# A change to a kernel

A Trainium2 kernel in Tile. Each change is traced through the code before it is run; then its result is given, and at the end why.

## The inputs

From the reference program:

~~~python
D_MODEL = 1024
BATCH = 1
SEQ = 256
DEPTH = 2
N_MIXERS = 2
N_ATTN_LAYERS = (DEPTH + 1) // 2
N_HGRN_LAYERS = DEPTH // 2
ATT_HEADS = 16
ATT_HEAD_DIM = 64
ATT_KV_HEADS = 2
Q_LORA_RANK = 256
IDX_HEADS = 8
IDX_DIM = 128
INDEX_TOPK = 256
Q_BLOCK = 128
ATT_KV_DIM = ATT_KV_HEADS * ATT_HEAD_DIM
ATT_IN_DIM = Q_LORA_RANK + 2 * ATT_KV_DIM + IDX_DIM + IDX_HEADS
HGRN_EXPAND = 128
HGRN_HEADS = D_MODEL // HGRN_EXPAND
HGRN_F_DIM = HGRN_HEADS * HGRN_EXPAND
HGRN_V_DIM = D_MODEL // HGRN_HEADS
HGRN_CHUNK = 64
HGRN_IN_DIM = 2 * HGRN_F_DIM + D_MODEL + D_MODEL
D_FF = -(-8 * D_MODEL // (3 * 256)) * 256
ROPE_THETA = 500000.0
ATT_ROT_DIM = ATT_HEAD_DIM // 4
IDX_ROT_DIM = IDX_DIM // 4
DEEPNORM_ALPHA = (2 * DEPTH) ** 0.25
DEEPNORM_BETA = (8 * DEPTH) ** -0.25
LN_EPS = 1e-5
RMS_EPS = 1e-6
DEPTH_2 = 1
CHUNK = 64
GLA_HEADS = 4
GLA_DK = 128
GLA_DV = 256
GLA_LOWRANK = 16
GLA_GATE_TEMP = 16.0
MLA_HEADS = 8
MLA_Q_LORA = 384
MLA_KV_LORA = 256
MLA_NOPE = 128
def setup_inputs(seed=0):
    out = dict(first_inputs(seed))
    for name, value in second_inputs(seed + 1).items():
        if name != "x":
            out[name + "_2"] = value
    return out
def setup_inputs(seed=0):
    import zlib
    import numpy as np
    out = dict(_drawn_inputs(seed))
    spreads = {}
    factors = {'att_g_cq': 7.5,
     'att_g_ik': 7.673,
     'att_b_ik': 8.0,
     'hgrn_g_norm': 7.647,
     'gla_norm_2': 27.536,
     'q_norm_2': 8.0,
     'kv_norm_2': 8.0,
     'b_gate_2': 8.0,
     'post_mix_norm_2': 3.307,
     'pre_ffn_norm_2': 3.423,
     'post_ffn_norm_2': 17.106,
     'b_a2_2': 3.976}
    for name, (base, spread) in spreads.items():
        noise = np.random.default_rng([zlib.crc32(name.encode()), seed]).standard_normal(out[name].shape)
        drawn = base * np.exp(spread * noise) if base else spread * noise
        out[name] = __import__('jax').numpy.asarray(drawn.astype(out[name].dtype))
    for name, factor in factors.items():
        out[name] = (out[name] * factor).astype(out[name].dtype)
    return out
~~~

## The kernel

This version passes the check below. Parts that the changes do not touch are left out, as marked.

~~~python
import contextlib
import math
import numpy as np
import concourse.bass as bass
from concourse import mybir
F32 = mybir.dt.float32
F32R = mybir.dt.float32r
BF16 = mybir.dt.bfloat16
I32 = mybir.dt.int32
U32 = mybir.dt.uint32
AF = mybir.ActivationFunctionType
ALU = mybir.AluOpType
AX = mybir.AxisListType
P = 128
D = 1024
DFF = 2816
ALPHA = 4.0 ** 0.25
LN_EPS = 1e-5
RMS_EPS = 1e-6
# ... lines 20 to 37 left out
def _consts():
# ... lines 39 to 47 left out
    for l in range(7):
# ... lines 49 to 51 left out
        lev.append(np.where(late, (r >= mid) & (r <= t), (r > t) & (r < mid)))
        if l:
            msk.append(((r % 64 // (2 * h) == t // (2 * h)) & ((r % (2 * h)) < h))[:, :64][:, late[0, :64]])
    lev.append(r <= t)
# ... lines 56 to 65 left out
    off, cols = {}, 0
    for k, v in c.items():
        off[k] = (cols, v.shape[1])
        cols += v.shape[1]
    return np.ascontiguousarray(np.concatenate(list(c.values()), 1).astype(np.float32)), off
CONSTS, OFF = _consts()
class Net:
    def __init__(self, tc, ins, consts, out, ctx):
        self.tc, self.nc, self.ins, self.consts, self.out = tc, tc.nc, ins, consts, out
        pool = lambda name, bufs, **kw: ctx.enter_context(tc.tile_pool(name=name, bufs=bufs, **kw))
        self.cp = pool("cp", 1)
        self.sb = {k: pool(k, n) for k, n in BUFS.items()}
        ps = bass.MemoryType.PSUM
# ... lines 79 to 91 stand in the diff
                    i, last[i.engine].name,
                    mybir.DependencyInfo(mybir.DependencyClass.NoSync, mybir.DependencyReason.DATA), reason="later",
                )
    def tile(self, tag, shape, dt, name):
        return self.sb[tag].tile(list(shape), dt, tag=tag, name=name)
    def w4(self, shape=(P, D), dt=F32, name="w4"):
        return self.tile("w4", shape, dt, name)
    def g4(self, shape=(P, D), dt=F32, name="g4"):
        return self.tile("g4", shape, dt, name)
    def w2(self, s, shape=(P, 512), dt=F32, name="w2"):
        return self.tile("w2a" if s == 0 else "w2b", shape, dt, name)
    def w1(self, s, shape=(P, 256), dt=F32, name="w1"):
        return self.tile("w1a" if s == 0 else "w1b", shape, dt, name)
    def sm(self, s, n=8, dt=F32, name="sm"):
        return self.tile("sma" if s == 0 else "smb", (P, n), dt, name)
    def xt(self, name="xt"):
        return self.tile("xt", (P, 8, P), F32R, name)
    def bank(self, tag, shape=(P, 512), name=None):
        tag = BANKS.get(tag, tag)
        return self.ps[tag].tile(list(shape), F32, tag=tag, name=name or tag)
    def const(self, key, rows=P):
        o, n = OFF[key]
        return self.consts[0:rows, o : o + n]
    def load(self, tile, src, queue=None):
# ... lines 116 to 124 left out
    def row(self, src, tile, queue=None):
        n = src.shape[0]
        return self.load(tile[:, :n], src[None, :].to_broadcast([P, n]), queue)
    def halves(self, hi, lo, src, eng=None):
        self.nc.scalar.activation(hi, src, AF.Copy)
        if eng is None:
            self.nc.vector.tensor_sub(lo, src, hi.bitcast(F32))
            return
        for i in range(0, src.shape[-1], PIECE):
            c = slice(i, min(i + PIECE, src.shape[-1]))
            eng.tensor_sub(lo[:, c], src[:, c], hi[:, c].bitcast(F32))
    def unit(self, view, src, n, key=None):
        raw = self.tile("raw", (P, 1024), F32, "raw")
        hi = self.tile("rhi", (P, 1024), F32R, "rhi")
        lo = self.tile("rlo", (P, 1024), F32R, "rlo")
        self.nc.sync.dma_start(view(raw), src)
        self.halves(hi[:, :n], lo[:, :n], raw[:, :n], self.nc.gpsimd if key in ON_POOL else None)
        return hi, lo
    def group(self, w, c0, cn, K, key=None, k=0):
        KT = K // P
        step = max(1, 1024 // cn)
        res = []
        for k0 in range(k, KT, step):
            kt = min(step, KT - k0)
            hi, lo = self.unit(
                lambda raw: raw[:, : kt * cn].rearrange("p (k n) -> p k n", k=kt),
                w[k0 * P : (k0 + kt) * P, c0 : c0 + cn].rearrange("(k p) n -> p k n", p=P),
                kt * cn, key,
            )
# ... lines 154 to 159 stand in the diff
        mm(out, xh, wl, start=False, stop=False)
        mm(out, xl, wh, start=False, stop=stop)
    def proj(self, out, X, grp, sl=slice(None)):
        n = len(grp)
        for i, (k, wh, wl) in enumerate(grp):
            self.mm3(out, X[0][:, k, :], X[1][:, k, :], wh[:, sl], wl[:, sl], i == 0, i == n - 1)
    def copy(self, out, in_, site):
        if site in ON_ACT:
            self.nc.scalar.activation(out, in_, AF.Copy)
        else:
            self.nc.vector.tensor_copy(out, in_)
    def scaled(self, out, in_, scale, site):
        if site in ON_ACT:
            self.nc.scalar.activation(out, in_, AF.Copy, scale=scale)
        else:
            self.nc.vector.tensor_scalar(out, in_, scale, None, ALU.mult)
    def blocksT(self, blocks, tag="t"):
        tp = self.bank(tag, (P, 4, P))
        for j, b in enumerate(blocks):
            self.nc.tensor.transpose(tp[:, j, :], b, self.ident)
        return tp[:, : len(blocks), :]
    def cols(self, src, a, n):
        return [src[:, (a + j) * P : (a + j + 1) * P] for j in range(n)]
    def splitT(self, src, hi, lo, nb, tag="t"):
        for a in range(0, nb, 4):
            m = min(4, nb - a)
            self.halves(hi[:, a : a + m, :], lo[:, a : a + m, :], self.blocksT(self.cols(src, a, m), tag))
    def newT(self, src, tag="t"):
# ... lines 188 to 193 stand in the diff
        return r
    def rstd(self, s, src, n, eps):
        self.nc.vector.tensor_scalar(src, src, eps, None, ALU.add)
        return self.root(s, src, n)
    def meanvar(self, s, views):
        st = self.sm(s, 12, name="st")
        for i, v in enumerate(views):
            self.nc.vector.bn_stats(st[:, 6 * i : 6 * i + 6], v)
        mv = self.sm(s, 2, name="mv")
        self.nc.vector.bn_aggr(mv, st[:, : 6 * len(views)])
        return mv
    def meansq(self, src, dst, junk, n):
        self.nc.scalar.activation(junk[:, : src.shape[-1]], src, AF.Square, scale=n ** -0.5, accum_out=dst)
    def ln_residual(self, t, ys, g, b):
        nc, X = self.nc, self.X[t]
        for n in range(2):
            h = X[:, n * 512 : (n + 1) * 512]
            nc.vector.scalar_tensor_tensor(h, h, ALPHA, ys[n], ALU.mult, ALU.add)
        mv = self.meanvar(t, [X[:, 0:512], X[:, 512:1024]])
        r = self.rstd(t, mv[:, 1:2], 1, LN_EPS)
        for n in range(2):
            c = slice(n * 512, (n + 1) * 512)
            nc.vector.scalar_tensor_tensor(X[:, c], X[:, c], mv[:, 0:1], g[:, c], ALU.subtract, ALU.mult)
            nc.vector.scalar_tensor_tensor(X[:, c], X[:, c], r, b[:, c], ALU.mult, ALU.add)
    def ln_rows(self, l, i):
        return [self.row(self.ins[k][l, i], self.w4(name=k)) for k in ("ln_g", "ln_b")]
    def norm_heads(self, s, o, heads, d, dst):
        nc = self.nc
        sq = self.w2(s, (P, heads, d), name="sq")
        nc.scalar.activation(sq, o, AF.Square, scale=d ** -0.5)
        ss = self.sm(s, heads, name="ss")
        nc.vector.tensor_reduce(ss, sq, AX.X, ALU.add)
        r = self.rstd(s, ss, heads, RMS_EPS)
        nc.vector.tensor_tensor(
            dst.rearrange("p (h d) -> p h d", h=heads), o, r[:, :heads, None].to_broadcast([P, heads, d]), ALU.mult
        )
    def tables(self, s, o, n, eng):
        nc = self.nc
        pf = self.sm(s, 2, name="pos")
# ... lines 233 to 236 left out
        for t in range(2):
            eng.tensor_scalar(ang[:, t * n : (t + 1) * n], self.inv[:, o : o + n], pf[:, t : t + 1], None, ALU.mult)
        M = 12582912.0
        def rnd(dst, src, c):
            eng.tensor_scalar(dst, src, c, M, ALU.mult, ALU.add)
            eng.tensor_scalar(dst, dst, -M, None, ALU.add)
        def take(src, k, piece):
            if eng is nc.vector:
                eng.scalar_tensor_tensor(r, k, -piece, src, ALU.mult, ALU.add)
                return
            eng.tensor_scalar(tmp, k, piece, None, ALU.mult)
            eng.tensor_tensor(r, src, tmp, ALU.subtract)
        def pieces(value, bits, count):
            res = []
            for _ in range(count):
                e = math.floor(math.log2(value)) - bits + 1
                x = math.floor(value / 2.0 ** e) * 2.0 ** e
                res.append(x)
                value -= x
            return res
        big, small = pieces(math.pi * 4096, 6, 6), pieces(math.pi, 10, 4)
        rnd(k1, ang, 1.0 / (math.pi * 4096))
        src = ang
# ... lines 260 to 263 left out
        src = ang
# ... lines 265 to 269 left out
        eng.tensor_scalar(a, a, 2.0, None, ALU.mult)
        eng.tensor_tensor(a, a, k0, ALU.subtract)
        eng.tensor_tensor(a, a, a, ALU.mult)
        eng.tensor_scalar(a, a, -2.0, 1.0, ALU.mult, ALU.add)
        def finish():
            nc.scalar.activation(s, r, AF.Sin)
            nc.scalar.activation(tmp, r, AF.Sin, scale=0.5)
            eng.tensor_tensor(tmp, tmp, tmp, ALU.mult)
            eng.tensor_scalar(tmp, tmp, -2.0, 1.0, ALU.mult, ALU.add)
            three = lambda x: x.rearrange("p (t n) -> p t n", t=2)
            eng.tensor_tensor(self.cos[:, :, o : o + n], three(tmp), three(a), ALU.mult)
            eng.tensor_tensor(self.sin[:, :, 1, o : o + n], three(s), three(a), ALU.mult)
            eng.tensor_scalar(self.sin[:, :, 0, o : o + n], self.sin[:, :, 1, o : o + n], -1.0, None, ALU.mult)
        return finish
    def rope(self, t, x, heads, half, off, site):
# ... lines 285 to 288 left out
        new = self.w1 if n <= 256 else self.w2
        m1, m2 = (new(t, (P, n), name=k).rearrange("p (h s e) -> p h s e", h=heads, s=2) for k in ("m1", "m2"))
        c = self.cos[:, t, off : off + half]
        s = self.sin[:, t, :, off : off + half]
        e1, e2, e3 = (nc.gpsimd if site + k in ON_POOL else nc.vector for k in "abc")
        e1.tensor_tensor(m1, v, c[:, None, None, :].to_broadcast(sh), ALU.mult)
        e2.tensor_tensor(m2, v[:, :, ::-1, :], s[:, None, :, :].to_broadcast(sh), ALU.mult)
        e3.tensor_tensor(v, m1, m2, ALU.add)
    def setup(self):
# ... lines 298 to 306 stand in the diff
        self.cos = self.cp.tile([P, 2, n], F32, name="cos")
        self.sin = self.cp.tile([P, 2, 2, n], F32, name="sin")
        both = self.load(self.cp.tile([P, P + n], F32, name="ident"), self.consts[:, 0 : P + n], nc.scalar)
        self.ident, self.inv = both[:, :P], both[:, P:]
        self.posi = [self.cp.tile([P, 2], I32, name=f"pos{i}") for i in range(2)]
        for i, (pos, q) in enumerate(((ins["positions"], nc.scalar), (ins["positions_2"], nc.gpsimd))):
            self.load(self.posi[i], pos.rearrange("o (t p) -> p (o t)", p=P), q)
        self.nhalf = self.cp.tile([P, 8], F32, name="nhalf")
# ... lines 315 to 317 left out
        nc.scalar.activation(self.sm(0, 1, name="sin"), self.one, AF.Sin)
        self.negI = self.cp.tile([P, P], BF16, name="negI")
        nc.vector.tensor_scalar(self.negI, self.ident, NEG, None, ALU.mult)
    def turner(self, dst, src=None):
        def turn(t):
            dst[t] = self.newT(self.X[t] if src is None else src[t])
        return turn
    def dsa(self, dst):
        nc, ins = self.nc, self.ins
        w_in, w_uq, w_iq, w_o = (ins[k][0] for k in ("att_w_in", "att_w_uq", "att_w_iq", "att_w_o"))
        gv = self.row(ins["vec_a"], self.w4(name="vec_a"))
        gcq, gik, bik = gv[:, 0:256], gv[:, 256:384], gv[:, 384:512]
        cmask = self.load(self.w4((P, 256), name="cmask"), self.const("cmask"))
# ... lines 331 to 337 stand in the diff
            a = self.bank("dA%d" % t)
            self.proj(a[:, :384], XT[t], w["A"])
# ... lines 340 to 352 stand in the diff
            nc.vector.tensor_copy(kd[:, :, ::3, :], k[:, :, None, :].to_broadcast([P, 2, 2, 64]))
            tp = self.blocksT(self.cols(kd.rearrange("p g s d -> p (g s d)"), 0, 4), T[t])
            self.copy(kT[:, :, :, t * P : (t + 1) * P], tp.rearrange("p (g e) d -> p g e d", g=2), "d_kT")
        def inB(t):
# ... lines 357 to 363 stand in the diff
            nc.vector.tensor_scalar(wi[t], a[:, 256:264], 8 ** -0.5 * 128 ** -0.5, None, ALU.mult)
            ki = self.w1(t, (P, P), name="ki")
            nc.vector.scalar_tensor_tensor(ki, a[:, 128:256], mv[:, 0:1], gik, ALU.subtract, ALU.mult)
            nc.vector.scalar_tensor_tensor(ki, ki, r, bik, ALU.mult, ALU.add)
            self.rope(t, ki[:, None, :], 1, 16, 8, "rx%d" % t)
# ... lines 369 to 376 stand in the diff
        def score(t, n):
            nk = (t + 1) * P
            sc = keep[t][:, 128:384]
            prev = sc if n else cmask[:, 256 - nk :]
            per = 512 // nk
            qiT = self.w2(t, (P, 4, P), name="qiT")
            up(t, n, w["iq"], 1.0, 4, 16, 8, qiT, "ri")
            for h0 in range(0, 4, per):
                a = self.bank("dS%d" % t, (P, per, nk))
                for j in range(per):
                    nc.tensor.matmul(a[:, j, :], qiT[:, h0 + j, :], kiT[:, :nk], start=True, stop=True)
                rl = self.w2(t, (P, per, nk), name="rl")
# ... lines 389 to 392 left out
                for j in range(per):
                    h = 4 * n + h0 + j
                    nc.vector.scalar_tensor_tensor(
                        sc[:, :nk], rl[:, j, :], wi[t][:, h : h + 1], prev[:, :nk], ALU.mult, ALU.add
                    )
                    prev = sc
        def pick(t):
            nk = (t + 1) * P
# ... lines 401 to 403 left out
            for _ in range(8):
                m8 = self.sm(t, 8, name="m8")
                nc.vector.max(m8, src[:, :nk])
                nc.vector.match_replace(work[:, :nk], m8, src[:, :nk], -FMAX)
                src = work
            out = keep[t][:, 384:512].bitcast(BF16)
            nc.vector.tensor_tensor(out[:, :nk], work[:, :nk], sc[:, :nk], ALU.is_ge)
        def query(t, n):
            if n == 0:
                qT[t] = self.w4((P, 8, P), name="qT")
            up(t, n, w["uq"], 0.125, 8, 8, 0, qT[t][:, 4 * n : 4 * n + 4, :], "rq")
        def attend(t, g):
            nk = (t + 1) * P
            per = 512 // nk
# ... lines 418 to 446 stand in the diff
            elif key == "A2":
                w["A"] += self.group(w_in, 0, 384, D, "dsa_A2", 4)
# ... lines 449 to 455 stand in the diff
            if s == 0:
                w["r"] = self.tables(0, 0, 24, nc.vector)
            else:
# ... lines 459 to 478 stand in the diff
        p = self.w2(s, (P, per, nk), name="p")
        for j in range(per):
            nc.scalar.activation(p[:, j, :], L[:, j, :], AF.Exp, bias=nm[:, j : j + 1], accum_out=ss[:, j : j + 1])
# ... lines 482 to 490 stand in the diff
        at = [sum(CHUNKS[:i]) for i in range(len(CHUNKS))]
        last = len(CHUNKS) - 1
        groups, sil, hT = {}, {}, {}
        def group(key, ci, w, *args):
            if (key, ci) not in groups:
                groups[key, ci] = self.group(w, *args)
            return groups[key, ci]
        def first(ci, t):
            cn = CHUNKS[ci]
            a = self.bank("a")
            self.proj(a[:, :cn], HT[t], group("g", ci, wg, at[ci], cn, D))
            sil[ci, t] = self.w2(t, name="sil")
            nc.scalar.activation(sil[ci, t][:, :cn], a[:, :cn], AF.Silu)
        def second(ci, t):
            cn = CHUNKS[ci]
            a = self.bank("a")
            self.proj(a[:, :cn], HT[t], group("u", ci, wu, at[ci], cn, D))
            nc.vector.tensor_mul(sil[ci, t][:, :cn], a[:, :cn], sil[ci, t][:, :cn])
        def turned(ci, t):
            h = hT[ci, t] = (self.w2(t, (P, 4, P), F32R, name="hth"), self.w2(t, (P, 4, P), F32R, name="htl"))
            self.splitT(sil[ci, t], h[0], h[1], CHUNKS[ci] // P)
        def down(ci, t, part):
            cn = CHUNKS[ci]
            grp = group("d", ci, wd[at[ci] : at[ci] + cn, :], 0, 1024, cn)
            half = len(grp) // 2
            for k, wh, wl in grp if ci == last else grp[part * half : part * half + half]:
                for n in (part,) if ci == last else range(2):
                    c = slice(n * 512, (n + 1) * 512)
                    self.mm3(
                        Y[t][n], hT[ci, t][0][:, k, :], hT[ci, t][1][:, k, :], wh[:, c], wl[:, c],
# ... lines 521 to 527 stand in the diff
            middle = [m + x for m, x in zip(middle, ASIDE)]
        self.run(
            " ".join([(HEAD0, HEAD1, HEAD2)[i], *middle, (TAIL0, TAIL1, TAIL2)[i]]),
            {"g": first, "u": second, "h": turned, "d": down, "n": lambda t: finish(t, Y[t]), "z": turn, "x": beside},
        )
    def ffn_ln(self, i, HT, dst, aside=None, scale=None):
        ins = self.ins
        g, b = self.ln_rows(i, 1)
        def finish(t, y):
            self.ln_residual(t, y, g, b)
            if scale is not None:
                src[t] = self.rms_scaled(t, scale)
        src = None if scale is None else [None, None]
        turn = self.turner(dst, src)
        self.ffn(i, HT, ins["ffn_w_gate"][i], ins["ffn_w_up"][i], ins["ffn_w_down"][i], finish, turn, aside)
    def hgrn_bound(self):
        nc, ins = self.nc, self.ins
        lg = [self.w2(0, (8, P), name="lg") for _ in range(2)]
        for i in range(2):
            self.load(lg[i], ins["hgrn_lb_logits"][i].rearrange("(a b) -> a b", b=P))
        mx = self.w2(0, (8, P), name="mx")
# ... lines 549 to 559 left out
    def hgrn_consts(self):
        nc, ins, mx = self.nc, self.ins, self.bound
        stage = [self.w4(name="stage") for _ in range(3)]
        sel = self.load(stage[0][0:8, :], self.const("sel", 8)).rearrange("p (a b) -> p a b", a=8)
        lb = self.w4(name="lb")
        for n in range(2):
            tp = self.bank("t", (P, 4, P))
            for j in range(4):
                nc.tensor.matmul(tp[:, j, :], sel[:, n * 4 + j, :], mx, start=True, stop=True)
            c = slice(n * 512, (n + 1) * 512)
            self.copy(lb[:, c], tp.rearrange("p a b -> p (a b)"), "h_lb")
        lev = self.w4(dt=F32R, name="lev")
        nc.vector.tensor_copy(lev, self.load(stage[1], self.const("lev")))
        msk = self.w1(1, (P, 6, 32), mybir.dt.uint8, name="msk")
        o, n = OFF["msk"]
        both = self.load(stage[2][:, : n + P + 64], self.consts[:, o : o + n + P + 64])
# ... lines 576 to 582 left out
    def hgrn(self, XT, dst):
        nc, ins = self.nc, self.ins
        w_in, w_o = ins["hgrn_w_in"][0], ins["hgrn_w_o"][0]
        lb, lev, msk, suf, id64, gn = self.hgrn_held
        fg, q, v, sg, qT, kT, lf, dg = ([None, None] for _ in range(8))
        def evac(kind, t, n, a):
            c = slice(n * 512, (n + 1) * 512)
# ... lines 590 to 597 left out
            else:
                nc.scalar.activation(o, a, AF.Sigmoid)
                u = self.w2(t, name="u")
                nc.vector.scalar_tensor_tensor(u, o, 1.0, lb[:, c], ALU.subtract, ALU.mult)
                nc.vector.scalar_tensor_tensor(o, o, 2.0 ** -64, u, ALU.max, ALU.subtract)
        def logs(t):
            lf[t] = (self.tile("rhi", (P, D), F32R, "lfh"), self.tile("rlo", (P, D), F32R, "lfl"))
            for n in range(2):
                c = slice(n * 512, (n + 1) * 512)
                x = self.w2(t, name="lf")
                nc.scalar.activation(x, fg[t][:, c], AF.Ln)
                self.halves(lf[t][0][:, c], lf[t][1][:, c], x)
                nc.vector.tensor_scalar(fg[t][:, c], fg[t][:, c], -1.0, 1.0, ALU.mult, ALU.add)
        def turned(t):
            dg[t] = self.sm(t, 8, name="dg")
            qT[t], kT[t] = self.w4((P, 8, P), name="qT"), self.w4((P, 8, P), name="kT")
            for n in range(2):
                c, b = slice(n * 512, (n + 1) * 512), slice(4 * n, 4 * n + 4)
                qk = self.w2(t, (P, 4, P), name="qk")
                nc.gpsimd.tensor_tensor(qk.rearrange("p h d -> p (h d)"), q[t][:, c], fg[t][:, c], ALU.mult)
                nc.vector.tensor_reduce(dg[t][:, b], qk, AX.X, ALU.add)
                self.copy(qT[t][:, b, :], self.blocksT(self.cols(q[t], 4 * n, 4), "hT"), "h_qT")
                self.copy(kT[t][:, b, :], self.blocksT(self.cols(fg[t], 4 * n, 4), "hT"), "h_kT")
        S = [None]
        def state():
            S[0] = self.w4((P, 8, P), name="S")
            for n in range(2):
                c = slice(n * 512, (n + 1) * 512)
                a = self.bank("hE")
                nc.tensor.matmul(a, suf, lf[0][0][:, c], start=True, stop=False)
                nc.tensor.matmul(a, suf, lf[0][1][:, c], start=False, stop=True)
                e = self.w2(0, name="e")
                nc.scalar.activation(e, a, AF.Exp)
                nc.vector.tensor_mul(e, e, fg[0][:, c])
                a = self.bank("hS", (P, 4, P))
# ... lines 633 to 639 left out
        def pair(t, i):
            hs = slice(2 * i, 2 * i + 2)
# ... lines 642 to 645 left out
            eng.tensor_tensor(
                b, id64[:, None, :].to_broadcast([P, 2, 64]),
                dg[t][:, hs].rearrange("p (j o) -> p j o", o=1).to_broadcast([P, 2, 64]), ALU.mult,
            )
            for l0 in range(0, 7 + t, 2):
                m = min(2, 7 + t - l0)
                x = self.bank("hx%d" % (l0 // 2), (P, 2, 2, P), name="lx")
                rhs = lev[:, l0 * P : (l0 + m) * P].rearrange("p (l n) -> p l n", l=m)
                for j in range(2):
                    c = slice((2 * i + j) * P, (2 * i + j + 1) * P)
                    nc.tensor.matmul(x[:, j, :m, :], lf[t][0][:, c], rhs, start=True, stop=False)
                    nc.tensor.matmul(x[:, j, :m, :], lf[t][1][:, c], rhs, start=False, stop=True)
                e = self.w2(l0 // 2 % 2, (P, 2, 2, P), name="e")
                nc.scalar.activation(e[:, :, :m, :], x[:, :, :m, :], AF.Exp)
                for l in range(l0, l0 + m):
                    y = e[:, :, l - l0, :]
                    if l == 7:
                        nc.vector.tensor_mul(y, y, qT[t][:, hs, :])
                        continue
                    nc.vector.tensor_mul(part(y, l, 1), part(y, l, 1), part(qT[t][:, hs, :], l, 1))
                    eng = nc.gpsimd if "h_k%d" % l in ON_POOL else nc.vector
                    eng.tensor_tensor(part(y, l, 0), part(y, l, 0), part(kT[t][:, hs, :], l, 0), ALU.mult)
                lv = self.bank("hv%d" % (l0 // 2), (P, 2, 2, 64), name="lv")
# ... lines 669 to 680 left out
                for l in range(max(l0, 1), min(l0 + m, 7)):
                    m3 = msk[:, l - 1, :].rearrange("p (b e) -> p b e", e=64 >> l)
                    nc.vector.copy_predicated(
                        part(b, l, 1), m3[:, None, :, :].to_broadcast([P, 2] + list(m3.shape[1:])),
# ... lines 685 to 688 left out
            if i % 2 == 0:
                self.ho = self.bank("ho", (P, 4, P), name="o")
# ... lines 691 to 698 left out
        groups, ys, rows, OT = {}, ([], []), [], [None, None]
        at = {"f0": 1024, "f1": 1536, "q0": 0, "q1": 512, "i0": 2048, "i1": 2560, "g0": 3072, "g1": 3584}
        def project(key, t):
            if key not in groups:
                groups[key] = self.group(w_in, at[key], 512, D, "hgrn_" + key)
            a = self.bank("hP")
            self.proj(a, XT[t], groups[key])
            evac(key[0], t, int(key[1]), a)
        def gated(t, n):
            if n == 0:
                OT[t] = (self.xt("oh"), self.xt("ol"))
# ... lines 710 to 747 left out
    def add_rms(self, t, ys, g):
# ... lines 749 to 754 left out
        for n, c in enumerate(cs):
            X = self.X[t][:, c]
            nc.vector.scalar_tensor_tensor(X, yg[n], r, X, ALU.mult, ALU.add)
    def block2(self, XT):
# ... lines 759 to 767 left out
        raw = self.load(self.w1(1, (P, P), name="raw"), self.const("suf64"))
# ... lines 769 to 783 left out
        def low_rank(t, a, n, row, dst):
            ss = self.sm(t, 1, name="ss")
# ... lines 786 to 829 left out
        groups = {}
# ... lines 831 to 837 left out
        def decay(t, part):
# ... lines 839 to 851 left out
            hi, lo = self.w2(t, dt=F32R, name="lah"), self.w2(t, dt=F32R, name="lal")
            self.halves(hi, lo, z)
            a = self.bank("md")
            nc.tensor.matmul(a, suf, hi, start=True, stop=False)
            nc.tensor.matmul(a, suf, lo, start=False, stop=True)
            tp = self.bank("mi", (P, 4, 2))
            for h in range(4):
                nc.tensor.matmul(tp[:, h, :], z[:, h * P : (h + 1) * P], ind, start=True, stop=True)
            nc.scalar.activation(z, a, AF.Exp, scale=1.0 / 16)
            for c in (1, 0):
                nc.vector.scalar_tensor_tensor(kg[t][:, c, :], z, ind[:, c : c + 1], kg[t][:, 0, :], ALU.mult, ALU.mult)
            dec[t] = self.sm(t, 8, name="dec")
            nc.scalar.activation(dec[t], tp.rearrange("p h c -> p (h c)"), AF.Exp, scale=1.0 / 16)
        state, go = [None], {}
        def gla(t, c):
            if c == 0:
                go[t] = [self.bank("mo", (P, 2, 256), name="o") for _ in range(2)]
            o = go[t]
            r = slice(c * 64, (c + 1) * 64)
            S = self.w4((P, 4, 256), name="S")
            for m in range(2):
                a = self.bank("mk", (P, 2, 256), name="kv")
# ... lines 874 to 881 left out
                else:
                    for j in range(2):
                        h = 2 * m + j
                        d = dec[t][:, h * 2 + c : h * 2 + c + 1]
                        nc.vector.scalar_tensor_tensor(
                            S[:, h, :], state[0][:, h, :], d, a[:, j, :], ALU.mult, ALU.add
# ... lines 888 to 892 left out
        def gla_gate(t):
            for n in range(2):
# ... lines 895 to 897 left out
                nc.gpsimd.tensor_tensor(o3, o3, gn[:, None, :].to_broadcast([P, 2, 256]), ALU.mult)
        def gla_norm(t):
            for m in range(2):
                c = slice(m * 512, (m + 1) * 512)
                self.norm_heads(t, go[t][m], 2, 256, v[t][:, c])
                nc.vector.tensor_mul(v[t][:, c], v[t][:, c], sg[t][:, c])
        uq = w("w_uq").rearrange("(k p) (h c) -> p k h c", p=P, c=192)
        ukv = w("w_ukv").rearrange("(k p) (h c) -> p k h c", p=P, c=256)
        def heads_unit(src, k, c0, cn, key):
            hi, lo = self.unit(
                lambda raw: raw[:, : 8 * cn].rearrange("p (h c) -> p h c", h=8), src[:, k, :, c0 : c0 + cn], 8 * cn, key
            )
            return k, hi[:, : 8 * cn], lo[:, : 8 * cn]
        def feat(dst, h, grp, xT, scale, key):
            a = self.bank("mf", (P, 2, 256))
            for j in range(2):
                c = slice((h + j) * P, (h + j + 1) * P)
                for i, (k, wh, wl) in enumerate(grp):
                    xh, xl = (x[:, k, :, :].rearrange("p t n -> p (t n)") for x in xT)
                    self.mm3(a[:, j, :], wh[:, c], wl[:, c], xh, xl, i == 0, i == len(grp) - 1)
            o = dst[:, h % 4 : h % 4 + 2, :]
            self.scaled(o, a, scale, key)
        scale = 192 ** -0.5
        qpT = self.w4((P, 2, 4, P), name="qpT")
        qnT, knT, vm = ([None] * 2 for _ in range(3))
        def heads_group(key, src, n, c0, cn):
            if key not in groups:
                groups[key] = [heads_unit(src, k, c0, cn, "b2_" + key) for k in range(n)]
            return groups[key]
        def q_pe(t):
            a = self.bank("mq")
            self.proj(a, (cqT[0][:, :, t, :], cqT[1][:, :, t, :]), heads_group("qp", uq, 3, 128, 64))
            qp = self.w2(t, (P, 8, 64), name="qp")
            self.scaled(qp, a.rearrange("p (h d) -> p h d", h=8), scale, "qp")
            self.rope(t, qp, 8, 32, 24, "mq%d" % t)
            self.copy(qpT[:, t, :, :], self.blocksT(self.cols(qp.rearrange("p h d -> p (h d)"), 0, 4), "mt"), "qpT")
        def q_nope(h):
            if h % 4 == 0:
                qnT[h // 4] = self.w4((P, 4, 256), name="qnT")
            feat(qnT[h // 4], h, heads_group("qn", uq, 3, 0, 128), cqT, scale, "qn%d" % h)
# ... lines 938 to 941 left out
        def value(t, n):
            if n == 0:
                vm[t] = self.w4(name="vm")
            a = self.bank("mv")
            c = slice(n * 512, (n + 1) * 512)
            self.proj(a, (ckT[0][:, :, t, :], ckT[1][:, :, t, :]), heads_group("vm", ukv, 2, 128, 128), c)
            self.copy(vm[t][:, c], a, "vm%d" % n)
        OM = [None, None]
        def attend(t, b):
            nk = (t + 1) * P
            per = 512 // nk
            if b == 0:
                OM[t] = (self.xt("oh"), self.xt("ol"))
            oT = self.bank("mO", (P, 4, P), name="oT")
            for h0 in range(4 * b, 4 * b + 4, per):
                L = self.bank("mL", (P, per, nk), name="L")
                nc.tensor.matmul(L, mq, mk[:, None, 256 - nk :].to_broadcast([P, per, nk]), start=True, stop=False)
                for j in range(0, per, 2):
                    nc.tensor.matmul(
                        L[:, j : j + 2, :], qpT[:, t, (h0 + j) // 2, :], kpT[:, :, :nk], start=False, stop=False
                    )
                for j in range(per):
                    h = h0 + j
                    nc.tensor.matmul(
                        L[:, j, :], qnT[h // 4][:, h % 4, t * P : (t + 1) * P], knT[h // 4][:, h % 4, :nk],
                        start=False, stop=j == per - 1,
                    )
                pT = self.softmaxT(t, L, per, nk, "m%d" % ((h0 // per) % 2))
                for j in range(per):
                    h = h0 + j
                    for kc in range(t + 1):
                        nc.tensor.matmul(
                            oT[:, h % 4, :], vm[kc][:, h * P : (h + 1) * P], pT[:, j * (t + 1) + kc, :],
                            start=kc == 0, stop=kc == t,
                        )
            c = slice(4 * b, 4 * b + 4)
            self.halves(OM[t][0][:, c, :], OM[t][1][:, c, :], oT)
        gate, rows = [[None, None], [None, None]], {}
        bg, w_gate = w("b_gate"), w("w_gate")
        def gates(i, n, t):
            key, c0 = ("gate", i, n), i * D + n * 512
            if key not in groups:
                groups[key] = self.group(w_gate, c0, 512, D, "b2_gate")
                rows[key] = self.row(bg[c0 : c0 + 512], self.w2(1, name="bg"))
            if n == 0:
                gate[i][t] = self.g4(name="gate")
            a = self.bank("mg")
            self.proj(a, XT[t], groups[key])
            o = gate[i][t][:, n * 512 : (n + 1) * 512]
# ... lines 991 to 995 left out
        def mix_turn(t):
            mT[t] = self.newT(gate[0][t])
        def out(key, X, tag, n, t):
            if (key, n) not in groups:
                groups[key, n] = self.group(w(key), n * 512, 512, D, "b2_" + key)
            a = self.bank(tag)
            self.proj(a, X, groups[key, n])
            return a
        def gla_out(n, t):
            o = gate[0][t][:, n * 512 : (n + 1) * 512]
            nc.vector.tensor_mul(o, out("w_o_gla", vT[t], "mG", n, t), o)
        def mla_out(n, t):
            c = slice(n * 512, (n + 1) * 512)
            g, o = gate[1][t][:, c], gate[0][t][:, c]
            nc.vector.tensor_mul(g, out("w_o_mla", OM[t], "mM", n, t), g)
            nc.vector.tensor_add(o, o, g)
        HT, src, ys, wide = [None, None], [None, None], ([], []), {}
        def mix_out(n, t):
            ys[t].append(out("w_out", mT[t], ("y0", "y1")[t], n, t))
# ... lines 1015 to 1020 left out
        self.run(
            MIX,
            {
                "P": project, "d": decay, "s": gla, "G": gla_gate, "N": gla_norm, "qp": q_pe, "qn": q_nope, "kn": k_nope,
                "vm": value, "a": attend, "g": gates, "vt": gla_turn, "og": gla_out, "om": mla_out, "mt": mix_turn,
                "o": mix_out, "n": close, "z": self.turner(HT, src),
            },
        )
        og = self.row(w("post_ffn_norm"), self.w4(name="og"))
        def finish(t, y):
            self.add_rms(t, y, og)
            for n, q in enumerate((nc.sync, nc.scalar)):
# ... lines 1033 to 1039 stand in the diff
}
ON_ACT = {
    "d_k", "d_kT", "d_relu0", "d_relu1", "d_s0", "d_s1", "d_up00", "d_up10", "d_up11", "d_v", "h_g", "h_kT", "h_lb",
    "h_qT", "ha", "haT", "kg", "kn2", "kn6", "kp", "kpT", "pTm1", "pd0", "pd1", "qg", "qgT", "qn2", "qn4", "qp",
    "sg", "vg", "vm0", "vm1",
}
BANKS = {
    "dA0": "y0", "dA1": "y0", "dB0": "a", "dB1": "y0", "dU0": "a", "dU1": "y0", "dS0": "t", "dS1": "y1", "dT0": "t",
    "dT1": "y1", "dL0": "a", "dL1": "a", "dO0": "t", "dO1": "t", "dP0": "t", "dP1": "y1", "hP": "a", "hT": "t",
    "hE": "a", "hS": "y1", "ho": "y1", "hG": "t", "hx0": "t", "hx1": "t", "hx2": "t", "hx3": "t", "hv0": "y0",
    "hv1": "y0", "hv2": "y1", "hv3": "y1", "mP": "a", "mt": "y0", "mz": "t", "md": "t", "mi": "y1", "mo": "y1",
    "mk": "t", "mf": "a", "mq": "a", "mv": "y0", "mO": "y0", "mL": "a", "mP0": "t", "mP1": "t", "mg": "y1",
    "mG": "y1", "mM": "a",
# ... lines 1053 to 1060 stand in the diff
    "d.1.0.1 d.1.1.0 d.1.1.1"
)
HEAD1 = (
    "g.0.0 u.0.0 Z g.0.1 u.0.1 g.1.0 h.0.0 g.1.1 u.1.0 h.0.1 d.0.0.0 d.0.1.0 d.0.1.1 h.1.0 u.1.1 d.0.0.1 h.1.1 d.1.0.0 "
    "d.1.0.1 d.1.1.0 d.1.1.1"
)
HEAD2 = (
    "g.0.0 u.0.0 Z g.0.1 h.0.0 u.0.1 d.0.0.0 d.0.0.1 g.1.0 g.1.1 h.0.1 u.1.0 d.0.1.0 d.0.1.1 h.1.0 u.1.1 d.1.0.0 h.1.1 "
# ... lines 1069 to 1098 left out
BUFS = dict(raw=4, rhi=9, rlo=9, xt=6, w4=10, g4=4, w2a=4, w2b=4, w1a=5, w1b=5, sma=20, smb=20)
def build(tc, ins, consts, out, stop=None):
    with contextlib.ExitStack() as ctx:
        net = Net(tc, ins, consts, out, ctx)
        net.setup()
        def halt(name):
            if name == stop:
                for t in range(2):
                    tc.nc.sync.dma_start(out[0, t * P : (t + 1) * P, :], net.X[t])
# ... lines 1108 to 1112 left out
        net.ffn_ln(0, H0, X1, [net.angles, net.hgrn_bound, net.hgrn_consts])
# ... lines 1114 to 1119 left out
        net.ffn_ln(1, H1, X2, scale=g)
# ... lines 1121 to 1137 left out
def kernel(**inputs):
# ... lines 1139 to 1151 left out
    out = nc.dram_tensor("out_0_dram", (1, 2 * P, D), F32, kind="ExternalOutput").ap()
# ... lines 1153 to 1156 left out
~~~

## The check

Each version is built for the chip and then run in the instruction-level simulator with its race detector on. The run must end, and the outputs must be finite and agree with the reference within bounds. A version can fail by a data race, a semaphore race, a deadlock, NaN or inf, wrong values, a read of memory that it has not written, or a refusal by the build. The simulator fills memory that was never written with NaN and refuses most reads of bytes that still belong to an earlier tile. Tile gives a tile its slot at its first write; tiles of one tag take their slots in the order in which the code first writes them, while other ready work may be reordered; a deadlock over slots is found when the kernel is built. The race detector takes semaphore waits and drains, with what follows from them, as order. Queue order serves between TensorE's matmuls and transposes, except in the row-tile case below; on another engine it does not order a compute instruction's write after an earlier compute instruction's read, whatever the distance. It also counts as data races, when nothing orders them, two engines on one PSUM bank and 32-partition quadrant, reads included; two matmuls from different row tiles of one tiling mode into one bank and quadrant; and two Pool instructions in which different Q7 cores both read or both write the same 16 partitions, the cores being counted from each operand's start partition. A wait on an engine's compute instruction covers its earlier compute instructions. Most reads of SBUF or PSUM bytes last written under another tensor's name are refused, padding included.

## Change 1, to the kernel above

~~~diff
--- before.py
+++ after.py
@@ -79,13 +79,14 @@
         self.ps = {k: pool("ps" + k, 2, space=ps) for k in ("a", "t", "y0", "y1")}
         self.pin = tc.keep_in_program_order
         self.carried = None
+        self.under = []
     @contextlib.contextmanager
-    def later(self):
+    def later(self, *engines):
         traced = self.nc.cur_bb.bb.instructions
         n = len(traced)
         last = {i.engine: i for i in traced}
         yield
-        engines = {self.nc.vector.engine, self.nc.scalar.engine, self.nc.tensor.engine}
+        engines = {e.engine for e in engines}
         for i in traced[n:]:
             if i.engine in engines and i.engine in last:
                 self.tc.add_manual_dep(
@@ -154,6 +155,17 @@
             for j in range(kt):
                 res.append((k0 + j, hi[:, j * cn : (j + 1) * cn], lo[:, j * cn : (j + 1) * cn]))
         return res
+    def whole(self, w, K):
+        res = []
+        for k in range(K // P):
+            raw = self.tile(("rhi", "rlo")[k % 2], (P, 1024), F32, "whole")
+            self.nc.sync.dma_start(raw, w[k * P : (k + 1) * P, :])
+            res.append(raw)
+        return res
+    def proj4(self, out, xT, grp, sl):
+        n = len(grp)
+        for k, w in enumerate(grp):
+            self.nc.tensor.matmul(out, xT[:, k, :], w[:, sl], start=k == 0, stop=k == n - 1)
     def mm3(self, out, xh, xl, wh, wl, start, stop):
         mm = self.nc.tensor.matmul
         mm(out, xh, wh, start=start, stop=False)
@@ -188,6 +200,10 @@
         X = (self.xt("xh"), self.xt("xl"))
         self.splitT(src, X[0], X[1], 8, tag)
         return X
+    def rstd_aside(self, s, src, n, scale, eps):
+        v = self.sm(s, n, name="rv")
+        self.nc.gpsimd.tensor_scalar(v, src, scale, eps, ALU.mult, ALU.add)
+        return self.root(s, v, n)
     def root(self, s, v, n):
         r = self.sm(s, n, name="rs")
         self.nc.gpsimd.tensor_tensor(r, v, self.nhalf[:, :n], ALU.pow)
@@ -298,9 +314,12 @@
         nc, ins = self.nc, self.ins
         warm = self.w2(1, (P, 1024), BF16, name="warm")
         nc.gpsimd.memset(warm, 0.0)
-        a = self.bank("y1")
-        for i in range(WARM):
-            nc.tensor.matmul(a, warm[:, 0:P], warm[:, 512:1024], start=i == 0, stop=i == WARM - 1)
+        def keep_warm(count):
+            a = self.bank("a")
+            for i in range(count):
+                nc.tensor.matmul(a, warm[:, 0:P], warm[:, 512:1024], start=i == 0, stop=i == count - 1)
+        self.keep_warm = keep_warm
+        keep_warm(WARM)
         self.X = [self.cp.tile([P, D], F32, name=f"x{t}") for t in range(2)]
         self.load(self.X[0], ins["x"][0, 0:P, :], nc.sync)
         n = len(INV)
@@ -331,7 +350,7 @@
         kT = self.w4((P, 2, 2, 256), name="kT")
         kiT = self.w4((P, 256), name="kiT")
         XT, cq, vs, wi, qT, OT = ([None] * 2 for _ in range(6))
-        w = {}
+        w, turned_last = {}, [None]
         keep = [self.w4(name="keep") for _ in range(2)]
         T = ("dT0", "dT1")
         def inA(t):
@@ -340,13 +359,12 @@
             ss = self.sm(t, 1, name="ss")
             n = self.w1(t, name="cqn")
             self.meansq(a[:, :256], ss, n, 256)
-            r = self.rstd(t, ss, 1, RMS_EPS)
+            r = self.rstd_aside(t, ss, 1, 1.0, RMS_EPS)
             nc.vector.scalar_tensor_tensor(n, a[:, :256], r, gcq, ALU.mult, ALU.mult)
             k = self.w1(t, (P, 2, 64), name="k")
             self.copy(k, a[:, 256:384].rearrange("p (g d) -> p g d", g=2), "d_k")
-            c = self.xt("cq")
-            cq[t] = (c[:, 0:2, :], c[:, 2:4, :])
-            self.splitT(n, cq[t][0], cq[t][1], 2, T[t])
+            cq[t] = self.tile("xt", (P, 2, P), F32, "cq")
+            nc.scalar.activation(cq[t], self.blocksT(self.cols(n, 0, 2), T[t]), AF.Copy)
             self.rope(t, k, 2, 8, 0, "rk%d" % t)
             kd = self.w2(t, (P, 2, 4, 64), name="kd")
             nc.gpsimd.memset(kd, 0.0)
@@ -357,7 +375,7 @@
             a = self.bank("dB%d" % t)
             self.proj(a[:, :264], XT[t], w["B"])
             mv = self.meanvar(t, [a[:, 128:256]])
-            r = self.rstd(t, mv[:, 1:2], 1, LN_EPS)
+            r = self.rstd_aside(t, mv[:, 1:2], 1, 1.0, LN_EPS)
             vs[t] = keep[t][:, 0:128]
             self.copy(vs[t], a[:, 0:128], "d_v")
             wi[t] = self.sm(t, 8, name="wi")
@@ -369,8 +387,8 @@
             self.copy(kiT[:, t * P : (t + 1) * P], self.blocksT([ki], T[t])[:, 0, :], "d_kiT")
         def up(t, n, grp, scale, heads, half, off, dst, site):
             a = self.bank("dU%d" % t)
-            self.proj(a, cq[t], grp, slice(n * 512, (n + 1) * 512))
-            s = self.w2(t, name="up")
+            self.proj4(a, cq[t], grp, slice(n * 512, (n + 1) * 512))
+            s = turned_last[0] = self.w2(t, name="up")
             self.scaled(s, a, scale, "d_s%d" % n)
             self.rope(t, s.rearrange("p (h d) -> p h d", h=heads), heads, half, off, "%s%d%d" % (site, t, n))
             self.copy(dst, self.blocksT(self.cols(s, 0, 4), T[t]), "d_up%d%d" % (t, n))
@@ -418,29 +436,38 @@
             nsel = keep[t][:, 384:512].bitcast(BF16)
             if g == 0:
                 OT[t] = (self.xt("oh"), self.xt("ol"))
-            if True:
-                oT = self.bank("dO%d" % t, (P, 4, P), name="oT")
-                for i, h0 in enumerate(range(0, 8, per)):
-                    L = self.bank("dL%d" % t, (P, per, nk), name="L")
+            oT = []
+            def logits(h0, i):
+                L = self.bank("dL%d" % t, (P, per, nk), name="L")
+                for j in range(0, per, 2):
                     nc.tensor.matmul(
-                        L, self.negI, nsel[:, None, :nk].to_broadcast([P, per, nk]), start=True, stop=False
+                        L[:, j : j + 2, :], qT[t][:, g * 4 + (h0 + j) // 2, :], kT[:, g, :, :nk],
+                        start=j == 0, stop=False,
                     )
-                    for j in range(0, per, 2):
+                nc.tensor.matmul(
+                    L, self.negI, nsel[:, None, :nk].to_broadcast([P, per, nk]), start=False, stop=True
+                )
+                return self.softmax(t, L, per, nk, "d%d" % (i % 2))
+            def values(h0, pT):
+                if not oT:
+                    oT.append(self.bank("dO%d" % t, (P, 4, P), name="oT"))
+                for j in range(per):
+                    h = h0 + j
+                    e = (h % 2) * 64
+                    for kc in range(t + 1):
                         nc.tensor.matmul(
-                            L[:, j : j + 2, :], qT[t][:, g * 4 + (h0 + j) // 2, :], kT[:, g, :, :nk],
-                            start=False, stop=j == per - 2,
+                            oT[0][e : e + 64, h // 2, :], vs[kc][:, g * 64 : (g + 1) * 64],
+                            pT[:, j * (t + 1) + kc, :], start=kc == 0, stop=kc == t,
                         )
-                    pT = self.softmaxT(t, L, per, nk, "d%d" % (i % 2))
-                    for j in range(per):
-                        h = h0 + j
-                        e = (h % 2) * 64
-                        for kc in range(t + 1):
-                            nc.tensor.matmul(
-                                oT[e : e + 64, h // 2, :], vs[kc][:, g * 64 : (g + 1) * 64],
-                                pT[:, j * (t + 1) + kc, :], start=kc == 0, stop=kc == t,
-                            )
-                b = slice(g * 4, g * 4 + 4)
-                self.halves(OT[t][0][:, b, :], OT[t][1][:, b, :], oT)
+                if h0 + per == 8:
+                    b = slice(g * 4, g * 4 + 4)
+                    self.halves(OT[t][0][:, b, :], OT[t][1][:, b, :], oT[0])
+            for i, h0 in enumerate(range(0, 8, per)):
+                self.flow(
+                    lambda h0=h0, i=i: logits(h0, i),
+                    lambda p, i=i: self.probsT(t, p, "d%d" % (i % 2)),
+                    lambda pT, h0=h0: values(h0, pT),
+                )
         def load(key):
             if key == "A":
                 w[key] = self.group(w_in, 0, 384, 512, "dsa_A")
@@ -449,7 +476,12 @@
             elif key == "B":
                 w[key] = self.group(w_in, 384, 264, D, "dsa_B")
             else:
-                w[key] = self.group({"iq": w_iq, "uq": w_uq}[key], 0, 1024, 256, "dsa_" + key)
+                w[key] = self.whole({"iq": w_iq, "uq": w_uq}[key], 256)
+        def load_out():
+            nc.gpsimd.tensor_copy(self.sm(1, 1, name="gate"), turned_last[0][:, 0:1])
+            for n in range(2):
+                with self.later(nc.gpsimd):
+                    groups[n] = self.group(w_o, n * 512, 512, D, "dsa_o")
         def turned(t):
             XT[t] = self.newT(self.X[t], T[t])
         def angles(s):
@@ -459,20 +491,28 @@
                 self.angles = self.tables(1, 24, 32, nc.gpsimd)
         steps = {
             "X": lambda t: self.load(self.X[t], ins["x"][0, t * P : (t + 1) * P, :], nc.sync),
-            "w": load, "x": turned, "r": angles, "f": lambda: w["r"](), "A": inA, "B": inB, "s": score, "p": pick, "q": query, "a": attend,
+            "w": load, "x": turned, "W": lambda: self.keep_warm(WARM_X), "r": angles, "f": lambda: w["r"](), "wo": load_out, "F": lambda: self.flow(), "A": inA, "B": inB, "s": score, "p": pick, "q": query, "a": attend,
         }
         groups, ys, rows = {}, ([], []), []
         def out(n, t):
             if not rows:
                 rows.extend(self.ln_rows(0, 0))
-            if n not in groups:
-                groups[n] = self.group(w_o, n * 512, 512, D, "dsa_o")
             ys[t].append(self.bank(("y0", "y1")[t]))
             self.proj(ys[t][n], OT[t], groups[n])
         def close(t):
             self.ln_residual(t, ys[t], *rows)
         self.run(DSA, {**steps, "o": out, "n": close, "z": self.turner(dst)})
-    def softmaxT(self, s, L, per, nk, site):
+    def flow(self, *stages):
+        if stages:
+            self.under.insert(0, [stages[0](), list(stages[1:])])
+            for block in self.under[1:]:
+                block[0] = block[1].pop(0)(block[0])
+        else:
+            for block in reversed(self.under):
+                while block[1]:
+                    block[0] = block[1].pop(0)(block[0])
+        self.under = [block for block in self.under if block[1]]
+    def softmax(self, s, L, per, nk, site):
         nc = self.nc
         nm, ss, rc = (self.sm(s, 4, name=k) for k in ("nm", "ss", "rc"))
         nc.vector.tensor_reduce(nm[:, :per], L, AX.X, ALU.max, negate=True)
@@ -482,9 +522,13 @@
         nc.vector.reciprocal(rc[:, :per], ss[:, :per])
         for j in range(per):
             self.scaled(p[:, j, :], p[:, j, :], rc[:, j : j + 1], "p" + site)
+        return p
+    def probsT(self, s, p, site):
         pT = self.w2(s, (P, 4, P), name="pT")
         self.copy(pT, self.blocksT(self.cols(p.rearrange("p h k -> p (h k)"), 0, 4), site[0] + "P%d" % s), "pT" + site)
         return pT
+    def softmaxT(self, s, L, per, nk, site):
+        return self.probsT(s, self.softmax(s, L, per, nk, site), site)
     def ffn(self, i, HT, wg, wu, wd, finish, turn=None, aside=None):
         nc = self.nc
         Y = [[self.bank(k) for n in range(2)] for k in ("y0", "y1")]
@@ -521,7 +565,7 @@
                         ci == 0 and k == 0, ci == last and k == len(grp) - 1,
                     )
         def beside(i):
-            with self.later():
+            with self.later(nc.vector, nc.scalar, nc.tensor):
                 aside[i]()
         middle = [MIDDLE.replace("C", str(c)) for c in range(2, last - 1)]
         if aside:
@@ -1033,7 +1077,7 @@
                 c = slice(n * 512, (n + 1) * 512)
                 q.dma_start(self.out[0, t * P : (t + 1) * P, c], self.X[t][:, c])
         self.ffn(2, HT, w("w_ffn_gate"), w("w_ffn_up"), w("w_ffn_down"), finish)
-WARM = 10
+WARM, WARM_X = 10, 13
 PIECE = 256
 ON_POOL = {
     "b2_g0", "b2_kn", "b2_vm", "b2_w_out", "dsa_o", "h_d", "h_k2", "h_k5", "hgrn_f0", "hgrn_q1", "rk0b",
@@ -1053,8 +1097,8 @@
 }
 CHUNKS = [512] * 5 + [256]
 DSA = (
-    "x.0 X.1 x.1 w.A w.A2 r.0 f w.iq A.0 w.B B.0 s.0.0 A.1 B.1 w.uq s.1.0 s.0.1 q.1.0 q.0.0 p.0 s.1.1 q.0.1 a.0.0 "
-    "q.1.1 p.1 a.0.1 a.1.0 a.1.1 o.0.0 o.1.0 n.0 o.0.1 z.0 o.1.1 n.1 r.1"
+    "r.0 f x.0 X.1 x.1 W w.A w.A2 w.iq A.0 w.B B.0 s.0.0 A.1 B.1 w.uq s.1.0 s.0.1 s.1.1 q.0.0 q.0.1 q.1.0 p.0 q.1.1 wo "
+    "a.0.0 a.0.1 p.1 a.1.0 o.0.0 a.1.1 o.1.0 n.0 F o.0.1 z.0 o.1.1 n.1 r.1"
 )
 HEAD0 = (
     "g.0.0 u.0.0 Z g.0.1 h.0.0 g.1.0 g.1.1 u.1.0 u.0.1 h.1.0 d.0.0.0 h.0.1 d.0.0.1 d.0.1.0 u.1.1 d.0.1.1 h.1.1 d.1.0.0 "
~~~

### Trace

1. Hunks in order.
- `__init__`/`later`: adds `self.under`; `later` now takes its engines as arguments.
- `whole`, `proj4`: raw fp32 weights in tags rhi and rlo, one fp32 matmul per K tile.
- `rstd_aside`: add-eps on Pool into a new sm tile.
- `setup`: warm matmuls move from bank y1 to bank a, and `warm` stays in use until step W.
- `inA`/`inB`/`up`: cq becomes one fp32 tile (P,2,P) in tag xt; the aside rstd is used; `turned_last` is recorded.
- `attend`: split into logits, probsT and values, driven by `flow`; mask matmul moved last.
- `load_out`: a Pool gate copy, then both w_o groups early.
- `softmax`/`probsT` split, `beside` argument, `WARM_X`, new DSA order.

2. `later`: `engines = {e.engine for e in engines}` evaluates the parameter before rebinding. `beside` passes vector, scalar and tensor, which is the old set. In `load_out` only Pool instructions get an edge, to the latest earlier Pool instruction. These edges point backwards in program order. Other callers, if any, stand in omitted lines.

3. `whole`: K=256 gives k=0 in rhi and k=1 in rlo, each `[128,1024]` F32, from rows 0:128 and 128:256. w_uq is 256 x (16·64) and w_iq 256 x (8·128), so the DMA shapes match. `proj4` does `xT[:, k, :]` (128x128) against `w[:, sl]` (128x512), out one 2 KiB bank, start at k=0 and stop at k=1. Both operands are F32, as in the score matmul of qiT and kiT.

Are there enough slots? Per tag: A 2, A2 2 (cn 384, step 2, four K tiles each), iq 1, B 3 (cn 264, step 3, 8 tiles), uq 1: 9 of 9. The w_o groups add 4+4 later and reuse slots of A, B, iq and uq, whose last readers (A.1, B.1, s.1.1, q.1.1) all precede `wo`. No wait points forward.

4. cq: `self.blocksT(self.cols(n, 0, 2), ...)` returns (P,2,128), copied whole by ScalarE into (P,2,P). `proj4` reads k=0,1 only, so all bytes read are written. Tag xt has 6 slots: XT0 two, XT1 two, cq two. OT0 then takes XT0's, free after B.0; OT1 takes XT1's, free after B.1; `z.0` takes the cq slots, free after q.1.1. This closes.

5. `rstd_aside`: `v` is written by Pool from `ss` or `mv[:, 1:2]`, both SBUF; `root` reads v and nhalf on Pool. Both cover partitions from 0, so each core handles its own 16. The value is (src·1+eps)^-0.5, as before.

6. Warm: is `warm` still held at W? It is a w2b tile written whole by the memset in setup; step W comes before any printed w2(1) allocation in DSA. r.0 uses s=0, so whatever its omitted tile lines take, the printed argument points at the a-side. The bank a tiles are written and never read, then released; later a users (dB0, dU0, dL) rotate over two. The tables moved before x.0 need inv and posi, loaded in setup.

7. Logits, t=0: nk=128, per=4. j=0 with start=True writes columns 0:256; j=2 with start=False writes 256:512; then negI over all 512. Does j=2 pick up stale PSUM? The Trainium skill's PSUM page says `first_mm` clears the bits of the whole 2 KiB bank in the quadrants written, here all four, and a matmul with a clear bit overwrites. So 256:512 is overwritten, and negI accumulates everywhere. t=1: per=2, nk=256, the single j=0 matmul covers all 512. Sum is unchanged up to order.

8. `flow` by hand. Blocks: a.0.0 gives b0,b1; a.0.1 b2,b3; a.1.0 b4..b7; a.1.1 b8..b11. At b0 only logits. At b1: logits b1, probsT b0. At b2: logits b2, probsT b1, values b0, which is then filtered out. Values b3 runs at b5, inside a.1.0. So `o.0.0` after a.1.0 finds OT[0] with both halves written (b1 closes g=0, b3 closes g=1). At b11: probsT b10, values b9. `F` walks oldest first: b10 values, then b11 probsT and values, so OT[1] is complete before `o.0.1`. Lambdas bind h0 and i as defaults; `oT` is a list per attend call.

9. w2 slots, 4 per side. Writing p_n: live p_{n-1} and pT_{n-2}. Then pT_{n-1}, first written by the copy after the transposes, the last readers of p_{n-1}: live p_n, pT_{n-2}, plus itself: 3 of 4. Next, values n-2 releases pT_{n-2}. At the t switch, b4's p goes to w2b while pT3 is w2a. So each request is met by an earlier reader; no cycle. The gate's reader of the q.1.1 `s` tile is traced before any p on w2b.

10. PSUM tag t, two banks: probsT b0, probsT b1, oT g0 (after b0's copy), probsT b2 (after b1's copy), then b1 values finish oT g0 and halves free it; probsT b3 and then oT g1 take whichever bank is free. For t=1, probsT uses y1 and only oT uses t. `o.0.0`/`o.1.0` take both y0 banks; a.1.1 uses a, y1 and t only. y1 goes to ys[1] after F. Closed.

11. oT values: `start=kc == 0, stop=kc == t` per head, each group finished before the next opens, so clearing the bank's bits loses nothing. K is 128 rows throughout, so no differing row tiles.

12. `load_out`: `turned_last[0][:, 0:1]` is the last `up` tile, fully written by `scaled`; Pool reads SBUF and writes one sm column. `groups` is assigned before `run`, both n are filled, and `out` reads `groups[n]` after `wo`. Key dsa_o is in ON_POOL, so the Pool subs wait behind the gate; the gate depends on q.1.1, whose weights need no raw tile. No cycle through raw's 4 slots.

13. w4: at `o.0.0` the named tiles are gv, cmask, kT, kiT, keep twice, qT twice, and two ln rows: 10 of 10, several already dead. Should the omitted tile in pick also be w4, gv and cmask free earlier.

14. Weighing: no fault was met. The riskiest new access is the start=False matmul on columns 256:512, closed by `start=j == 0` on the same bank; next is the w2 rotation, closed by the transposes in `probsT`. The omitted lines leave a modest doubt. The forecast is that the version passes.

Verdict before the run: it passes the check (chance of passing: 85 in 100).

### Result

The version passed the check. It also gave the right result on a Trainium2 chip.

## Why change 1 passed

A near version read memory that it had not written, or went out of bounds:

~~~text
RuntimeError: Attempt to read data for psum tensor oT_1098 (id: 64) accessed memory that's potentially conflicting with
  - oT_919 (line 112, 
~~~

From that version to this one:

~~~diff
--- before.py
+++ after.py
@@ -504,13 +504,13 @@
         self.run(DSA, {**steps, "o": out, "n": close, "z": self.turner(dst)})
     def flow(self, *stages):
-        under = self.under
         if stages:
-            under.insert(0, [stages[0](), stages[1:]])
-        for i, block in enumerate(list(under)):
-            if i or not stages:
-                for stage in block[1] if not stages else block[1][:1]:
-                    block[0] = stage(block[0])
-                block[1] = block[1][1:] if stages else ()
-        self.under = [b for b in under if b[1]]
+            self.under.insert(0, [stages[0](), list(stages[1:])])
+            for block in self.under[1:]:
+                block[0] = block[1].pop(0)(block[0])
+        else:
+            for block in reversed(self.under):
+                while block[1]:
+                    block[0] = block[1].pop(0)(block[0])
+        self.under = [block for block in self.under if block[1]]
     def softmax(self, s, L, per, nk, site):
         nc = self.nc
~~~

The easiest place to break is the drain at step `F`. `values` copies the shared accumulator out on position alone: `if h0 + per == 8` calls `self.halves(..., oT[0])`, whichever heads have been written. So the block with h0=6 must come last.

At `F` two blocks remain, newest first because of `self.under.insert(0, ...)`: h0=6 of `a.1.1`, still needing `probsT` and `values`, and h0=4, needing `values`. `for block in reversed(self.under)` finishes h0=4 first, so all four columns of `oT` are written before `halves` reads them.

The near version drained with `enumerate(list(under))`, so h0=6 ran to its end first. `halves` then read column 2 (heads 4 and 5, by `h // 2`) before any matmul had written it. The refused read is of `oT_1098`, likely the `a.1.1` tile, over bytes still belonging to the earlier `oT_919`. While stages are being fed, both versions advance the older blocks alike, one stage per call; the drain differs.

The rule that most reads of bytes last written under another tile's name are refused comes from the check, and the refusal here from the message; the order comes from the code.

The trace in hindsight. The forecast was right. Step 8 decided it: `F` walks oldest first, b10 values before b11, exactly where the near version differs. It did not spell out that `h0 + per == 8` makes that order necessary, and step 14 ranked the `start=False` matmul and the w2 rotation as riskier instead. Recounted: 2+2+1+3+1=9 rhi/rlo slots, 6 xt slots, 10 w4 tiles. Steps 6 and 13 lean on left-out lines of `tables` and `pick`; the build and run settle that no slot deadlock or refused read followed, and the chip result was right too.

To carry over. When a kernel's blocks are software-pipelined and the last one evacuates a shared PSUM tile by its index, run the drain by hand and check that every earlier block's writes come before that evacuation, not only in the steady state.
